# A change to a kernel

A Trainium2 kernel in Tile for eight cores. Each change is traced through the code before it is run; then its result is given, and at the end why.

## The inputs

From the reference program:

~~~python
D_MODEL = 1024
BATCH = 1
SEQ = 512
DEPTH = 1
PLE_DIM = 256
D_FF = 2816
GM_HEADS = 4
GM_HEAD_DIM = 128
GM_WIDTH = GM_HEADS * GM_HEAD_DIM
GM_CHUNK = 128
DN_HEADS = 4
DN_HEAD_DIM = 128
DN_WIDTH = DN_HEADS * DN_HEAD_DIM
DN_CHUNK = 64
N_DIR = 2
CONV_WIDTH = 5
MIX_WIDTH = GM_WIDTH + DN_WIDTH
EPS = 1e-6
SPLITS = (GM_WIDTH, 2 * GM_WIDTH, 2 * GM_WIDTH + 3 * DN_WIDTH, 2 * GM_WIDTH + 4 * DN_WIDTH,
          2 * GM_WIDTH + 4 * DN_WIDTH + N_DIR * DN_HEADS)
IN_COLS = 2 * GM_WIDTH + 4 * DN_WIDTH + 2 * N_DIR * DN_HEADS
kernel_name = 'hybrid_gmlp_gdn_macaron_encoder'
_drawn_inputs = setup_float32
def setup_float32(seed: int = 0) -> dict:
    key = jax.random.key(0)
    ks = jax.random.split(key, 32)
    f32 = jnp.float32
    L = DEPTH
    def nrm(i, shape, scale):
        return jax.random.normal(ks[i], shape, f32) * scale
    def gain(i, shape):
        return 1.0 + nrm(i, shape, 0.05)
    x = nrm(0, (BATCH, SEQ, D_MODEL), 1.0)
    p = nrm(1, (DEPTH, BATCH, SEQ, PLE_DIM), 1.0)
    a_log = jnp.log(jax.random.uniform(ks[13], (L, N_DIR, DN_HEADS), f32, 1.0, 16.0))
    dt = jnp.exp(jax.random.uniform(ks[14], (L, N_DIR, DN_HEADS), f32, math.log(1e-3), math.log(1e-1)))
    dt_bias = dt + jnp.log(-jnp.expm1(-dt))
    return {
        'x': x,
        'p': p,
        'ffn1_norm': gain(2, (L, D_MODEL)),
        'ffn1_w_gate': nrm(3, (L, D_MODEL, D_FF), D_MODEL ** -0.5),
        'ffn1_w_up': nrm(4, (L, D_MODEL, D_FF), D_MODEL ** -0.5),
        'ffn1_w_down': nrm(5, (L, D_FF, D_MODEL), D_FF ** -0.5),
        'mix_norm': gain(6, (L, D_MODEL)),
        'w_in': nrm(7, (L, D_MODEL, IN_COLS), D_MODEL ** -0.5),
        'gm_ln_g': gain(8, (L, GM_HEADS, GM_HEAD_DIM)),
        'gm_ln_b': nrm(9, (L, GM_HEADS, GM_HEAD_DIM), 0.02),
        'gm_ws': nrm(10, (L, GM_HEADS, GM_CHUNK, GM_CHUNK), GM_CHUNK ** -0.5),
        'gm_bs': 1.0 + nrm(11, (L, GM_HEADS, GM_CHUNK), 0.1),
        'dn_conv_w': nrm(12, (L, CONV_WIDTH, 3 * DN_WIDTH), CONV_WIDTH ** -0.5),
        'dn_a_log': a_log,
        'dn_dt_bias': dt_bias,
        'dn_out_norm': gain(15, (L, DN_HEAD_DIM)),
        'w_out': nrm(16, (L, MIX_WIDTH, D_MODEL), MIX_WIDTH ** -0.5),
        'ffn2_norm': gain(17, (L, D_MODEL)),
        'ffn2_w_gate': nrm(18, (L, D_MODEL, D_FF), D_MODEL ** -0.5),
        'ffn2_w_up': nrm(19, (L, D_MODEL, D_FF), D_MODEL ** -0.5),
        'ffn2_w_down': nrm(20, (L, D_FF, D_MODEL), D_FF ** -0.5),
        'ple_proj': nrm(21, (L, PLE_DIM, D_MODEL), PLE_DIM ** -0.5),
        'ple_norm': gain(22, (L, D_MODEL)),
        'ple_gate_norm': gain(23, (L, D_MODEL)),
        'ple_gate_w': nrm(24, (L, D_MODEL, D_MODEL), D_MODEL ** -0.5),
        'ple_gate_b': nrm(25, (L, D_MODEL), 0.02),
        'final_norm': gain(26, (D_MODEL,)),
    }
def setup_float32(seed=0):
    import zlib
    import numpy as np
    out = dict(_drawn_inputs(seed))
    spreads = {}
    factors = {'gm_ln_g': 3.47,
     'gm_ln_b': 8.0,
     'dn_out_norm': 3.674,
     'ffn2_norm': 3.811,
     'ple_norm': 10.168,
     'ple_gate_norm': 25.493,
     'ple_gate_b': 60.864}
    for name, (base, spread) in spreads.items():
        noise = np.random.default_rng([zlib.crc32(name.encode()), seed]).standard_normal(out[name].shape)
        drawn = base * np.exp(spread * noise) if base else spread * noise
        out[name] = __import__('jax').numpy.asarray(drawn.astype(out[name].dtype))
    for name, factor in factors.items():
        out[name] = (out[name] * factor).astype(out[name].dtype)
    return out
def setup_inputs():
    return {k: jnp.asarray(v).astype(jnp.bfloat16) for k, v in setup_float32(0).items()}
~~~

## The kernel

This version passes the check below. Parts that the changes do not touch are left out, as marked.

~~~python
import ml_dtypes
import numpy as np
import concourse.bass as bass
from concourse import mybir
AF = mybir.ActivationFunctionType
OP = mybir.AluOpType
BF = mybir.dt.bfloat16
F32 = mybir.dt.float32
I32 = mybir.dt.int32
GROUPS = [list(range(8))]
EPS = 1e-6
RB_MAGIC = 1597463007.0
def input_shard_spec():
    head = ("core_a", "core_b")
    every = ("core_a", "core_b", "hbm")
    return {
        "x": (None, every, None),
        "p": (None, None, every, None),
        "ffn1_w_gate": (None, None, every),
        "ffn1_w_up": (None, None, every),
        "ffn1_w_down": (None, every, None),
        "ffn2_w_gate": (None, None, every),
# ... lines 23 to 34 left out
        before = (i[:, None] <= i[None, :]) if d == 0 else (i[:, None] >= i[None, :])
# ... lines 36 to 48 left out
        def compact(m):
            return np.concatenate([m[0:64, 0:64], m[64:128, 64:128]], axis=0)
# ... lines 51 to 53 left out
        bts.append(np.concatenate(slots, axis=1))
# ... lines 55 to 62 left out
def kernel(tc, ins, outs):
# ... lines 64 to 68 left out
    NB = tb_np.shape[2]
# ... lines 70 to 72 left out
    tabc = nc.inline_tensor(cf_np, name="tabc")
    def after(dep, on):
        tc.add_manual_dep(
            dep.ins, on.ins.name,
            mybir.DependencyInfo(mybir.DependencyClass.Sync, mybir.DependencyReason.DATA),
            reason="order",
        )
    with tc.sbuf_pool(name="sb", bufs=1) as pool, tc.psum_pool(name="ps", bufs=8) as pp:
        cur = [pool]
        def T(name, shape, dt=BF, tag=None, bufs=None, pl=None):
            kw = {}
            if tag:
                kw = dict(tag=tag, bufs=bufs or 1)
            return (pl or cur[-1]).tile(shape, dt, name=name, **kw)
        def open_pool(name):
            cm = tc.tile_pool(name=name, bufs=1, reuse_waits="tile")
            cur.append(cm.__enter__())
            return cm
        def close_pool(cm):
            cur.pop()
            cm.__exit__(None, None, None)
        def PS(name, dt=F32):
            return pp.tile([128, 512 if dt == F32 else 1024], dt, name=name, tag="bank")
        V, S, G, PE, SY = nc.vector, nc.scalar, nc.gpsimd, nc.tensor, nc.sync
        every0 = [T(f"every0_{i}", [128, 8, 4, 64]) for i in range(2)]
        every1 = [T(f"every1_{i}", [128, 8, 4, 64]) for i in range(2)]
        every2 = every0
        gall = T("gall", [128, 8, 1, 16])
        PIECES = ((0, 4), (4, 2), (6, 2))
        rs1 = [T(f"rs1_{i}", [128, 8, n, 64]) for i, (_, n) in enumerate(PIECES)]
        rs2 = rs1
        yrecv = T("yrecv", [128, 8, 2, 64])
        shared = [*[t[:] for t in every0], *[t[:] for t in every1], gall[:], yrecv[:], *[t[:] for t in rs1]]
        with tc.collective(replica_groups=GROUPS, shared_outs=shared, sems=16) as cc, \
                tc.manual_schedule(engines={mybir.EngineType.Activation, mybir.EngineType.PE, mybir.EngineType.DVE, mybir.EngineType.Pool}):
            sem = iter(cc.sems)
            def gather(out, inp):
                s = next(sem)
                inc = cc.remote_dma_broadcast_einops(out, inp, remote_sem=s, repeat="R p a b -> S p R a b")
                cc.wait_inc(s, inc, acquire=[out])
            def alltoall(out, inp):
                s = next(sem)
                inc = cc.remote_dma_broadcast_einops(out, inp, remote_sem=s, rearrange="R p S a b -> S p R a b")
                cc.wait_inc(s, inc, acquire=[out])
# ... lines 117 to 128 left out
            def load_ffn(g_, u_, d_, which):
                r = []
                if g_ is not None:
                    r.append(SY.dma_start(out=g_[:], in_=ins[f"ffn{which}_w_gate"][0].rearrange("(k p) c -> p k c", p=128)))
                r.append(SY.dma_start(out=u_[:], in_=ins[f"ffn{which}_w_up"][0].rearrange("(k p) c -> p k c", p=128)))
                wd = ins[f"ffn{which}_w_down"][0]
                r.append(SY.dma_start(out=d_[:, 0:2, :], in_=wd[0:256, :].rearrange("(k p) c -> p k c", p=128)))
                r.append(SY.dma_start(out=d_[0:96, 2, :], in_=wd[256:352, :]))
                return r
# ... lines 138 to 147 left out
            LNEXP, EXPTANH, SILU, GELU = "natural_log_exp_and_others", "exp_and_others", "silu_and_others", "gelu_apprx_tanh_and_others"
            table = S.preload_act_table_set
            def newton(v, n, name, iters=2):
# ... lines 151 to 167 left out
                return y
            def rsqrt_act(src, n, scale, name):
                l = T(name + "_l", [128, n], F32)
                S.activation(l[:], src, AF.Ln, bias=epst[:], scale=scale)
                y = T(name + "_y", [128, n], F32)
                S.activation(y[:], l[:], AF.Exp, scale=-0.5)
                return y[:]
            def norm_T(parts, gcol, tag, out, before=None, wait=None, dest=None):
                sq = T("sq" + tag, [128, 8, 64])
                hg = T("hg" + tag, [128, 8, 64], F32)
                pn = PS("pn" + tag)
                def sums(d0, n):
                    for k in range(d0, d0 + n):
                        PE.matmul(pn[:, 0:64], ones[:], sq[:, k, :], start=k == 0, stop=k == 7)
                for i, (hp, d0, n) in enumerate(parts):
                    if before:
                        before(i)
                    if i == 1:
                        sums(*parts[0][1:])
                        if before:
                            before(2)
                    S.activation(sq[:, d0:d0 + n, :].rearrange("p k t -> p (k t)"), hp, AF.Square)
                    V.tensor_tensor(hg[:, d0:d0 + n, :], hp.rearrange("p (k t) -> p k t", k=n),
                                    gcol[:, d0:d0 + n].unsqueeze(2).to_broadcast([128, n, 64]), OP.mult)
                sums(*parts[1][1:])
                if wait:
                    wait()
                y = rsqrt_act(pn[:, 0:64], 64, 1.0 / 1024, "nn" + tag)
                G.tensor_tensor(out[:, 6:8, :], hg[:, 6:8, :], y.unsqueeze(1).to_broadcast([128, 2, 64]), OP.mult)
                r = V.tensor_tensor(out[:, 0:4, :], hg[:, 0:4, :], y.unsqueeze(1).to_broadcast([128, 4, 64]), OP.mult)
                if dest:
                    gather(dest[0][:], out[:, 0:4, :])
                V.tensor_tensor(out[:, 4:6, :], hg[:, 4:6, :], y.unsqueeze(1).to_broadcast([128, 2, 64]), OP.mult)
                if dest:
                    gather(dest[1][:], out[:, 4:8, :])
                return r
            def warm(rhs, n, tag):
                pwm = PS("warm" + tag)
                for i in range(n):
                    PE.matmul(pwm[:, 0:rhs.shape[-1]], ones[:], rhs, start=True, stop=True)
            def hilo(parts, tag):
                hi, lo = T("hi" + tag, [128, 512]), T("lo" + tag, [128, 512])
                for hp, d0, n in parts:
                    cs = slice(d0 * 64, (d0 + n) * 64)
                    S.activation(hi[:, cs], hp, AF.Copy)
                    V.tensor_tensor(lo[:, cs], hp, hi[:, cs], OP.subtract)
                return hi, lo
# ... lines 215 to 217 left out
            for dk in range(8):
                PE.matmul(px[dk // 4][:, dk % 4 * 64:(dk % 4 + 1) * 64], xown[:, dk * 128:(dk + 1) * 128], ident[0:64, 0:64], start=True, stop=True)
            pc0 = PS("pc0", BF)
            PE.transpose(pc0[:, 0:8], c0_r[:], ident[0:8, 0:8])
            col0 = T("col0", [128, 8], F32)
            V.tensor_copy(col0[:], pc0[:, 0:8])
            n0 = T("n0", [128, 8, 64])
            n0op = norm_T([(px[0][:, 0:256], 0, 4), (px[1][:, 0:256], 4, 4)], col0[:], "x", n0, dest=every0)
            table(SILU)
            for dm in load_ffn(None, w1u, w1d, 1):
                after(dm, n0op)
            cols_r = T("cols_r", [40, 128])
            SY.dma_start(out=cols_r[0:8, :], in_=ins["mix_norm"][0].rearrange("(k p) -> k p", p=128))
            SY.dma_start(out=cols_r[8:16, :], in_=ins["ffn2_norm"][0].rearrange("(k p) -> k p", p=128))
            SY.dma_start(out=cols_r[16:24, :], in_=ins["ple_gate_norm"][0].rearrange("(k p) -> k p", p=128))
            SY.dma_start(out=cols_r[24:25, :], in_=ins["dn_out_norm"][0:1, :])
# ... lines 234 to 250 left out
            cf = T("cf", [128, 256], F32)
            ws_r = T("ws_r", [128, 128])
            bs_r = T("bs_r", [1, 128])
            lng, lnb_ = T("lng", [128, 128]), T("lnb", [128, 128])
            pown = T("pown", [64, 256])
            identf = cf[:, 0:128]
            fcol, bcol = tf[:, 0:1], tf[:, 1:2]
            warm(n0[:].rearrange("p k t -> p (k t)"), 7, "0")
            colv = T("colv", [128, 40], F32)
            mixg, ffn2g, pleg, outn = colv[:, 0:8], colv[:, 8:16], colv[:, 16:24], colv[:, 24:25]
            diag = T("diag", [128, 15, 128])
            scf = T("scf", [128, 16], F32)
            ea = T("ea", [128, 8], F32)
            zp = [T(f"zp{j}", [128, 516]) for j in range(3)]
# ... lines 265 to 285 left out
            FFW = ((0, 128), (128, 128), (256, 96))
            def merge_tail(wg, wu, eng, tag, pl):
                wm = T("wm" + tag, [128, 8, 192], pl=pl)
                for o, w_, a, n in ((0, wg, 256, 64), (128, wg, 320, 32), (64, wu, 256, 64), (160, wu, 320, 32)):
                    eng.tensor_copy(wm[:, :, o:o + n], w_[:, :, a:a + n])
                return wm
            def ffn(mov, wg, wu, wd, wm, dests, tag, mid=None):
                hT = T("hT" + tag, [128, 3, 512])
                SG = lambda i: T(f"sg{tag}{i}", [128, 512], F32, tag="sg", bufs=3, pl=pool)
                pgs = [PS(f"pg{tag}{f}") for f in range(2)]
                for kh in range(2):
                    for f in range(2):
                        for k in range(4 * kh, 4 * kh + 4):
                            PE.matmul(pgs[f][:], wg[:, k, f * 128:(f + 1) * 128], mov(k, 0, 8), start=k == 0, stop=k == 7)
                sgs = [SG(0), SG(1)]
                for f in range(2):
                    S.activation(sgs[f][:], pgs[f][:], AF.Silu)
                pA, pB, sA = PS("pA" + tag), PS("pB" + tag), SG(2)
                if mid:
                    mid()
                for k in range(8):
                    PE.matmul(pA[:], wm[:, k, 0:128], mov(k, 0, 8), start=k == 0, stop=k == 7)
                S.activation(sA[64:128, :], pA[0:64, :], AF.Silu)
                V.tensor_tensor(hT[0:64, 2, :], sA[64:128, :], pA[64:128, :], OP.mult)
                for k in range(8):
                    for hf in range(2):
                        PE.matmul(pB[hf * 64:(hf + 1) * 64, 0:256], wm[:, k, 128:192], mov(k, 4 * hf, 4 * hf + 4), start=k == 0, stop=k == 7)
                for hf in range(2):
                    S.activation(sA[hf * 64 + 32:hf * 64 + 64, 0:256], pB[hf * 64:hf * 64 + 32, 0:256], AF.Silu)
                    V.tensor_tensor(hT[64:96, 2, hf * 256:(hf + 1) * 256], sA[hf * 64 + 32:hf * 64 + 64, 0:256], pB[hf * 64 + 32:hf * 64 + 64, 0:256], OP.mult)
                table(LNEXP)
                for f in range(2):
                    pu = PS(f"pu{tag}{f}")
                    for k in range(8):
                        PE.matmul(pu[:], wu[:, k, f * 128:(f + 1) * 128], mov(k, 0, 8), start=k == 0, stop=k == 7)
                    V.tensor_tensor(hT[:, f, :], sgs[f][:], pu[:], OP.mult)
                snds = [T(f"snd{tag}{piece}", [128, 8, n, 64], tag=f"snd{piece}", pl=pool) for piece, (_, n) in enumerate(PIECES)]
                pds = {}
                def down(dk, fs):
                    if dk not in pds:
                        pds[dk] = PS(f"pd{tag}{dk}")
                    for f in fs:
                        m = FFW[f][1]
                        PE.matmul(pds[dk][:], wd[0:m, f, dk * 128:(dk + 1) * 128], hT[0:m, f, :], start=f == 0, stop=f == 1)
                for dk in range(3):
                    down(dk, (0, 2))
                for piece, (d0, n) in enumerate(PIECES):
                    for q in range(n):
                        dk = d0 + q
                        down(dk, (1,) if dk < 3 else (0, 2, 1))
                        src = pds[dk][:].rearrange("p (s t) -> p s t", s=8)
                        if q % 2:
                            ev = S.activation(snds[piece][:, :, q, :], src, AF.Copy)
                        else:
                            V.tensor_copy(snds[piece][:, :, q, :], src)
                    alltoall(dests[piece][:], snds[piece][:])
                return ev
            def reduce_piece(recv, prs, piece):
                d0, n = PIECES[piece]
                pr, o = prs[d0 // 4], (d0 % 4) * 64
                for r in range(8):
                    PE.matmul(pr[:, o:o + n * 64], halfid[:], recv[piece][:, r, :, :].rearrange("p a b -> p (a b)"),
                              start=False, stop=r == 7, skip_group_check=True)
            def reduce_norm(recv, prs, gcol, tag, out, wrhs, nw2, dest):
                parts = [(prs[0][:, 0:256], 0, 4), (prs[1][:, 0:256], 4, 4)]
                norm_T(parts, gcol, tag, out, lambda i: reduce_piece(recv, prs, i),
                       (lambda: warm(wrhs, nw2, "s" + tag)) if nw2 else None, dest)
                return parts
            cur.pop()
            wm1 = merge_tail(w1g, w1u, V, "1", p1pool)
            lastev = ffn(lambda k, a, b: every0[k // 4][:, a:b, k % 4, :], w1g, w1u, w1d, wm1, rs1, "a", setup1)
            close_pool(p1)
            plate = open_pool("plate")
            w2g, w2u, w2d = T("w2g", [128, 8, 352]), T("w2u", [128, 8, 352]), T("w2d", [128, 3, 1024])
            wout, plew, gw = T("wout", [128, 8, 1024]), T("plew", [128, 2, 1024]), T("gw", [128, 8, 1024])
            plen, fin = T("plen", [128, 512]), T("fin", [128, 512])
            gb_r = T("gb_r", [1, 1024])
            cur.append(pool)
            mids = []
            for j, off in ((3, 512), (4, 0)):
                mids.append(SY.dma_start(out=wz[:, j, :, :], in_=wi[:, :, bass.ds(head * 128 + off, 128)]))
            mids.append(SY.dma_start(out=cf[:], in_=tabc[:, :]))
            mids.append(SY.dma_start(out=ws_r[:], in_=ins["gm_ws"][0, 0]))
            mids.append(SY.dma_start(out=bs_r[:], in_=ins["gm_bs"][0]))
            mids.append(SY.dma_start(out=lng[:], in_=ins["gm_ln_g"][0].partition_broadcast(128).rearrange("p o d -> p (o d)")))
            mids.append(SY.dma_start(out=lnb_[:], in_=ins["gm_ln_b"][0].partition_broadcast(128).rearrange("p o d -> p (o d)")))
            mids.append(SY.dma_start(out=pown[:], in_=ins["p"][0, 0]))
            for dm in mids:
                after(dm, lastev)
            pr1 = [PS("pr1a"), PS("pr1b")]
            for dk in range(8):
                PE.matmul(pr1[dk // 4][:, dk % 4 * 64:(dk % 4 + 1) * 64], xown[:, dk * 128:(dk + 1) * 128], ident[0:64, 0:64],
                          start=dk % 4 == 0, stop=False, skip_group_check=True)
            S.activation(ea[:], scf[:, 0:8], AF.Exp)
            n1 = T("n1", [128, 8, 64])
            h1p = reduce_norm(rs1, pr1, mixg, "m", n1, None, 0, every1)
            pw = PS("pw", BF)
            PE.transpose(pw[:, 0:128], ws_r[:], ident)
            pab = PS("pab")
            for hf in range(2):
                for k in range(8):
                    PE.matmul(pab[hf * 64:(hf + 1) * 64, 0:16], n1[:, k, :], wab16[:, k, :], start=k == 0, stop=k == 7)
            ab = T("ab", [128, 16], F32)
            V.tensor_tensor(ab[:, 0:8], pab[:, 0:8], scf[:, 8:16], OP.add)
# ... lines 390 to 401 left out
            ghl = T("ghl", [128, 1, 16])
            V.tensor_copy(ghl[:, 0, :], gv16[:])
            V.tensor_tensor(ghl[64:128, 0, :], gv16[64:128, :], ghl[64:128, 0, :], OP.subtract)
            gather(gall[:], ghl[:])
            table(EXPTANH)
            h1hi, h1lo = hilo(h1p, "1")
            V.tensor_copy(wsT[:], pw[:, 0:128])
            warm(n1[:].rearrange("p k t -> p (k t)"), 3, "1")
            og = T("og", [128, 256], F32)
            pm = open_pool("pm")
            pz = {}
            def zproj(j, ks):
                if j not in pz:
                    pz[j] = [PS(f"pz{j}a"), PS(f"pz{j}b")]
                for k in ks:
                    for hf in range(2):
                        PE.matmul(pz[j][hf][:, 0:256], wz[:, j, k, :], every1[k // 4][:, 4 * hf:4 * hf + 4, k % 4, :], start=k == 0, stop=k == 7)
            def zevac(j):
                r = V.tensor_copy(zp[j][:, 2:258], pz[j][0][:, 0:256])
                S.activation(zp[j][:, 258:514], pz[j][1][:, 0:256], AF.Copy)
                return r
            rows, pcv = [None] * 3, [None] * 3
            def conv(j, cs):
                if pcv[j] is None:
                    pcv[j] = PS(f"pcv{j}")
# ... lines 427 to 431 left out
            def silu2(j):
                rows[j] = T(f"rows{j}", [128, 4, 128])
                tw = T("tw", [128, 512], F32, tag="tw", bufs=2)
                S.activation(tw[:], pcv[j][:], AF.Tanh, scale=0.5)
                V.scalar_tensor_tensor(rows[j][:].rearrange("p c d -> p (c d)"), tw[:], 1.0, pcv[j][:], OP.add, OP.mult)
            def l2(r, nm):
                ss = l2_acts(r, nm)
                return l2_rest(r, nm, ss)
            def l2_acts(r, nm):
                jk = T("l2j" + nm, [128, 128], F32)
                ss = T("l2r" + nm, [128, 4], F32)
                for c in (2, 3):
                    S.activation(jk[:], r[:, c, :], AF.Square, accum_out=ss[:, c:c + 1])
                return ss
            def l2_rest(r, nm, ss):
# ... lines 447 to 452 left out
                return v[:]
            def b4(col4):
                return col4.unsqueeze(2).to_broadcast([128, 4, 128])
            def scale4(out, in_, col4):
                for c in range(4):
                    V.tensor_scalar(out[:, c, :], in_[:, c, :], col4[:, c:c + 1], None, OP.mult)
# ... lines 459 to 501 left out
            def dexp(dst, pe):
                for c in range(4):
                    S.activation(dst[:, c, :], pe[:, c * 128:(c + 1) * 128], AF.Exp, bias=ngc[:, c:c + 1])
# ... lines 505 to 540 left out
            def lev(l):
                return tb[:, 896 + l * 64:896 + (l + 1) * 64].unsqueeze(1).to_broadcast([128, 4, 64])
            D1, D2, D0 = T("D1", [128, 4, 64]), T("D2", [128, 4, 64]), T("D0", [128, 4, 64])
            V.scalar_tensor_tensor(D2[:], DTc[:], -1.0, lev(1), OP.mult, OP.mult)
            V.scalar_tensor_tensor(D1[:], DTc[:], -1.0, lev(0), OP.mult, OP.mult)
            zevac(2)
            V.scalar_tensor_tensor(D0[:], pdb[:, 512:768].rearrange("p (c m) -> p c m", c=4), -1.0, lev(6), OP.mult, OP.mult)
            dexp(DT, pe1)
            zg = T("zg", [128, 256], F32)
            S.activation(zg[:], pzg[:, 0:256], AF.Tanh, scale=0.5)
            V.scalar_tensor_tensor(og[:], zg[:], 1.0, pzg[:, 0:256], OP.add, OP.mult)
            G.tensor_scalar(og[:], og[:], hout[:], None, OP.mult)
            table(GELU)
            pv = PS("pv")
            def f_pv(c):
                for k in range(8):
                    PE.matmul(pv[:, c * 128:(c + 1) * 128], n2h[:, k, 2 * c:2 * c + 2, :].rearrange("p s t -> p (s t)"), wz[:, 3, k, :], start=k == 0, stop=k == 7)
            f_pv(0)
# ... lines 559 to 579 left out
            QKT = T("QKT", [128, 4, 128])
# ... lines 581 to 585 left out
            def bank(nm):
                if nm not in banks:
                    banks[nm] = PS(nm)
                return banks[nm]
            tws = {}
            def f_tw(j):
                rows[j] = T(f"rows{j}", [128, 4, 128])
                tws[j] = T("tw", [128, 512], F32, tag="tw", bufs=2)
                S.activation(tws[j][:], pcv[j][:], AF.Tanh, scale=0.5)
            def f_rows(j):
                V.scalar_tensor_tensor(rows[j][:].rearrange("p c d -> p (c d)"), tws[j][:], 1.0, pcv[j][:], OP.add, OP.mult)
            def f_rv():
                G.tensor_tensor(R[:, :, 0:128], rows[2][:], b4(hbeta[:]), OP.mult)
            def f_gl():
                V.tensor_scalar(hbeta[:], beta, 0.5, None, OP.mult)
                V.tensor_scalar(gl12[:, 2:3], gl[:, 2:3], bcol, None, OP.mult)
                V.tensor_scalar(gl12[:, 3:4], gl[:, 1:2], bcol, None, OP.mult)
                V.scalar_tensor_tensor(gl12[:, 0:1], gl[:, 1:2], fcol, gl12[:, 2:3], OP.mult, OP.add)
                V.scalar_tensor_tensor(gl12[:, 1:2], gl[:, 2:3], fcol, gl12[:, 3:4], OP.mult, OP.add)
            hbeta, gl12 = T("hbeta", [128, 4], F32), T("gl12", [128, 4], F32)
            def f_gv():
                S.activation(gv[:], pv[:, 0:256], AF.Gelu_apprx_tanh)
            def f_pkk():
                for c in range(4):
                    cs = slice(c * 128, (c + 1) * 128)
                    PE.matmul(bank("pkk")[:, cs], knT[:, cs], knT[:, cs], start=True, stop=True)
            def f_d7():
                for c in range(4):
                    PE.transpose(pdb[:, c * 128:(c + 1) * 128], DT7[:, c, :], ident)
                S.activation(D7[:].rearrange("p c m -> p (c m)"), pdb[:, 0:512], AF.Copy)
            def f_n7():
                V.scalar_tensor_tensor(N7[:], bank("pkk")[:].rearrange("p (c m) -> p c m", c=4), -1.0, D7[:], OP.mult, OP.mult)
            def f_stats():
                for c in range(2):
                    bst = T(f"bst{c}", [128, 6], F32)
                    V.bn_stats(bst[:], gv[:, c * 128:(c + 1) * 128])
                    V.bn_aggr(mv[:, c, :], bst[:])
                V.tensor_scalar(lr[:], mv[:, :, 1], EPS, None, OP.add)
                G.tensor_tensor(lr[:], lr[:], nhalf[:, 0:2], OP.pow)
            def f_ln():
                for c in range(2):
                    V.tensor_scalar(vt[:, c, :], gv[:, c * 128:(c + 1) * 128], mv[:, c, 0:1], lr[:, c:c + 1], OP.subtract, OP.mult)
                G.tensor_tensor(vt[:], vt[:], lng[:].unsqueeze(1).to_broadcast([128, 2, 128]), OP.mult)
                G.tensor_tensor(vln[:], vt[:], lnb_[:].unsqueeze(1).to_broadcast([128, 2, 128]), OP.add)
            def f_puu(ks):
                for k in ks:
                    PE.matmul(bank("puu")[:, 0:256], wz[:, 4, k, :], n2h[:, k, :, :], start=k == 0, stop=k == 7)
            def f_kd():
                V.tensor_scalar(kdf[:], kd[:], fcol, None, OP.mult)
                V.tensor_scalar(kdb[:], kd[:], bcol, None, OP.mult)
            qs = {}
            def f_qa():
                jk = T("l2jq", [128, 128], F32)
                ss = qs["ss"] = T("l2rq", [128, 4], F32)
                for c in range(4):
                    S.activation(jk[:], rows[1][:, c, :], AF.Square, accum_out=ss[:, c:c + 1])
            def f_qb():
                ss, v = qs["ss"], T("l2vq", [128, 4], F32)
                V.tensor_scalar(ss[:], ss[:], 4 * EPS, None, OP.add)
                G.tensor_tensor(v[:], ss[:], nhalf[:], OP.pow)
                qs["rq"] = v[:]
            def f_qn():
                V.tensor_scalar(rqs[:], qs["rq"], 128.0 ** -0.5, None, OP.mult)
                scale4(dQ, idq, rqs[:])
                V.tensor_tensor(rqe[:], rqs[:], eG, OP.mult)
            def zevac_s(j):
                for hf in range(2):
                    S.activation(zp[j][:, 2 + 256 * hf:258 + 256 * hf], pz[j][hf][:, 0:256], AF.Copy)
            def f_pq():
                for c in range(4):
                    PE.matmul(bank("pq")[:, c * 128:(c + 1) * 128], rows[1][:, c, :], dQ[:, c, :], start=True, stop=True)
                S.activation(qnT[:], bank("pq")[:], AF.Copy)
            def f_pqk():
                for c in range(4):
                    cs = slice(c * 128, (c + 1) * 128)
                    PE.matmul(bank("pqk")[:, cs], knT[:, cs], qnT[:, cs], start=True, stop=True)
                V.tensor_tensor(QKT[:], bank("pqk")[:].rearrange("p (c m) -> p c m", c=4), DT[:], OP.mult)
            def z1(*ks):
                return lambda: zproj(1, ks)
            def call(f, *a):
                return lambda: f(*a)
            fa = {2: (z1(0, 1), f_kd, f_gl),
                  3: (z1(4, 5), call(f_rows, 2), f_rv),
                  4: (call(conv, 1, (0, 1)), f_n7),
                  5: (call(f_puu, range(4)), call(f_rows, 1)),
                  6: (f_stats,)}
            fb = {2: (z1(2, 3), f_gv, call(f_tw, 2)),
                  3: (z1(6, 7), call(zevac_s, 1), f_pkk, f_d7),
                  4: (call(conv, 1, (2, 3)), call(f_tw, 1)),
                  5: (call(f_puu, range(4, 8)), f_qa),
                  6: (f_qb,)}
            CH = ((0, 3), (1, 2))
            hvs = [slice(hf * 64, (hf + 1) * 64) for hf in range(2)]
            XY = [XY1[:, :, 0:4:3, :], XY1[:, :, 1:3, :]]
            for l in range(2, 7):
                P = [None, None]
                p2s = [None, None]
# ... lines 683 to 692 left out
                for s_ in range(2):
# ... lines 694 to 701 left out
                    if l < 6:
                        V.tensor_tensor(XYn[:], p24, XY[s_], OP.add)
                    else:
                        V.tensor_tensor(XYn[:, 1], p24[:, 1], XY[s_][:, 1], OP.add)
                    XY[s_] = XYn[:]
                for fn in fb[l]:
                    fn()
            f_qn()
            tRs, ZTs = [None, None], [None, None]
            for s_ in range(2):
                pt = PS(f"pt{s_}")
                pZ = PS(f"pZ{s_}")
                PE.matmul(pZ[:, 0:256], ident, idq[:, 0:2, :].rearrange("p c m -> p (c m)"), start=True, stop=False, skip_group_check=True)
                for i, c in enumerate(CH[s_]):
                    for hs in hvs:
# ... lines 717 to 722 left out
                if s_ == 0:
                    V.tensor_copy(ZT[:].rearrange("p c m -> p (c m)"), pZ[:, 0:256])
                    S.activation(tR[:].rearrange("p c d -> p (c d)"), pt[:], AF.Copy)
                else:
                    S.activation(ZT[:].rearrange("p c m -> p (c m)"), pZ[:, 0:256], AF.Copy)
                    V.tensor_copy(tR[:].rearrange("p c d -> p (c d)"), pt[:])
            f_ln()
            un = [T(f"un{s_}", [128, 2, 2, 128]) for s_ in range(2)]
            for s_ in range(2):
                pu = PS(f"sol{s_}")
                for i in range(2):
                    PE.matmul(pu[:, i * 256:(i + 1) * 256], ZTs[s_][:, i, :], tRs[s_][:, i, :], start=True, stop=True)
                if s_ == 0:
                    S.activation(un[s_][:].rearrange("p c j d -> p (c j d)"), pu[:], AF.Copy)
                else:
                    V.tensor_copy(un[s_][:].rearrange("p c j d -> p (c j d)"), pu[:])
            f_pq()
            for c in range(4):
                S.activation(dE[:, c, :], idq[:, c, :], AF.Copy, scale=rqe[:, c:c + 1])
            where = {0: (0, 0), 3: (0, 1), 1: (1, 0), 2: (1, 1)}
            def uc(c):
                return un[where[c][0]][:, where[c][1], 0, :]
            def nwc(c):
                return un[where[c][0]][:, where[c][1], 1, :]
            pst = PS("pst")
            PE.matmul(pst[:, 0:128], kdf[:, 0, :], uc(0), start=True, stop=False)
# ... lines 749 to 752 left out
            AT = T("AT", [128, 2, 128])
# ... lines 754 to 761 left out
            def step(nm, i, s_in, cf_, cb_):
                ps_ = PS(nm)
                o = ps_[:, 0:128]
                PE.matmul(o, kdf[:, cf_, :], uc(cf_), start=True, stop=False)
                PE.matmul(o, kdb[:, cb_, :], uc(cb_), start=False, stop=False)
                PE.matmul(o, AT[:, i, :], s_in[:], start=False, stop=True)
                so = T(nm + "s", [128, 128])
                S.activation(so[:], o, AF.Copy)
                return so
            s2 = step("st2", 0, s1, 1, 2)
            pQ = PS("pQ")
            QF, QB = T("QF", [128, 3, 128]), T("QB", [128, 3, 128])
            for c in (1, 2, 0, 3):
                cs = slice(c * 128, (c + 1) * 128)
                PE.matmul(pQ[:, cs], rows[1][:, c, :], dE[:, c, :], start=True, stop=False)
                PE.matmul(pQ[:, cs], nwc(c), QKT[:, c, :], start=False, stop=True)
            psv = PS("psv")
            for c in range(2):
                cs = slice(c * 128, (c + 1) * 128)
                PE.matmul(psv[:, cs], vln[:, c, :], wsT[:], start=True, stop=False)
                PE.matmul(psv[:, cs], onerow[:], bs_r[:], start=False, stop=True)
            V.tensor_scalar(QF[:].rearrange("p c m -> p (c m)"), pQ[:, 128:512], fcol, None, OP.mult)
            s3 = step("st3", 1, s2, 2, 1)
            V.tensor_scalar(QB[:].rearrange("p c m -> p (c m)"), pQ[:, 0:384], bcol, None, OP.mult)
            poi, poo = PS("poi"), PS("poo")
            for c in (1, 2):
                cs = slice((c - 1) * 128, c * 128)
                PE.matmul(poi[:, cs], uc(c), QKT[:, c, :], start=True, stop=False)
                PE.matmul(poi[:, cs], (s1 if c == 1 else s2)[:], QF[:, c - 1, :], start=False, stop=False)
                PE.matmul(poi[:, cs], (s2 if c == 1 else s1)[:], QB[:, c, :], start=False, stop=True)
            for i, c in enumerate((0, 3)):
                cs = slice(i * 128, (i + 1) * 128)
                PE.matmul(poo[:, cs], uc(c), QKT[:, c, :], start=True, stop=False)
                PE.matmul(poo[:, cs], s3[:], QB[:, 0, :] if c == 0 else QF[:, 2, :], start=False, stop=True)
            V.tensor_tensor(ysend[:, bass.ds(dirn * 4, 4), 1, :], gu[:].rearrange("p (s t) -> p s t", s=4),
                            psv[:, 0:256].rearrange("p (s t) -> p s t", s=4), OP.mult)
            V.tensor_copy(ysend[:, 2:6, 0, :], poi[:, 0:256].rearrange("p (s t) -> p s t", s=4))
            S.activation(ysend[:].rearrange("p (c e) j t -> p c e j t", e=2)[:, 0:4:3, :, 0, :],
                         poo[:, 0:256].rearrange("p (c e t) -> p c e t", c=2, e=2), AF.Copy)
            table(LNEXP)
            alltoall(yrecv[:], ysend[:])
            close_pool(pm)
            pf = open_pool("pf")
            late = []
            late.append(SY.dma_start(out=wout[:], in_=ins["w_out"][0].rearrange("(k p) c -> p k c", p=128)))
            late += load_ffn(w2g, w2u, w2d, 2)
            late.append(SY.dma_start(out=plew[:], in_=ins["ple_proj"][0].rearrange("(k p) c -> p k c", p=128)))
            late.append(SY.dma_start(out=gw[:], in_=ins["ple_gate_w"][0].rearrange("(k p) c -> p k c", p=128)))
# ... lines 810 to 842 left out
            V.tensor_tensor(ydn[:].rearrange("p h t -> p (h t)"), oog[:], orr, OP.mult)
            def wo(part, i):
                for dk in range(4 * i, 4 * i + 4):
                    for kt in range(4 * part, 4 * part + 4):
                        rhs = ygm[:, kt, :] if kt < 4 else ydn[:, kt - 4, :]
                        PE.matmul(ph[i][:, dk % 4 * 64:(dk % 4 + 1) * 64], wout[:, kt, dk * 128:(dk + 1) * 128], rhs,
                                  start=False, stop=kt == 7, skip_group_check=True)
            wo(0, 0)
            wo(0, 1)
            n2 = T("n2", [128, 8, 64])
            php = [(ph[0][:, 0:256], 0, 4), (ph[1][:, 0:256], 4, 4)]
            norm_T(php, ffn2g, "f", n2, lambda i: wo(1, i) if i < 2 else None, dest=every2)
            table(SILU)
            h2hi, h2lo = hilo(php, "2")
            warm(n2[:].rearrange("p k t -> p (k t)"), 7, "2")
            ej, es = T("er_j", [128, 512], F32), T("er_s", [128, 1], F32)
            S.activation(ej[:], pe_[:], AF.Square, accum_out=es[:])
            pes = PS("pes")
            PE.matmul(pes[:, 0:1], cf[:, 128:256], es[:], start=True, stop=True)
            ev, er = T("er_v", [128, 1], F32), T("er_y", [128, 1], F32)
            V.tensor_scalar(ev[:], pes[:, 0:1], 1.0 / 1024, EPS, OP.mult, OP.add)
            G.tensor_tensor(er[:], ev[:], nhalf[:, 0:1], OP.pow)
            eh = T("eh", [128, 512], F32)
            V.tensor_scalar(eh[:], pe_[:], er[:], 0.5, OP.mult, OP.mult)
            G.tensor_tensor(eh[:], eh[:], plen[:], OP.mult)
            ffn(lambda k, a, b: every2[k // 4][:, a:b, k % 4, :], w2g, w2u, w2d, wm2, rs2, "b")
            pr2 = [PS("pr2a"), PS("pr2b")]
            for i in range(2):
                PE.matmul(pr2[i][:, 0:256], ident, h2hi[:, i * 256:(i + 1) * 256], start=True, stop=False, skip_group_check=True)
                PE.matmul(pr2[i][:, 0:256], ident, h2lo[:, i * 256:(i + 1) * 256], start=False, stop=False, skip_group_check=True)
            n3 = T("n3", [128, 8, 64])
            h3p = reduce_norm(rs2, pr2, pleg, "p", n3, h2hi[:], 4, None)
            table(EXPTANH)
            h3hi, h3lo = hilo(h3p, "3")
            pgt, ph3 = [PS("pgta"), PS("pgtb")], [PS("ph3a"), PS("ph3b")]
            def gate(i):
                for k in range(8):
                    for hf in range(2):
                        PE.matmul(pgt[i][hf * 64:(hf + 1) * 64, 0:256], n3[:, k, :], gw[:, k, hf * 512 + i * 256:hf * 512 + (i + 1) * 256], start=k == 0, stop=False)
                for hf in range(2):
                    PE.matmul(pgt[i][hf * 64:(hf + 1) * 64, 0:256], onerow[:, 0:64], gb_r[:, hf * 512 + i * 256:hf * 512 + (i + 1) * 256], start=False, stop=True)
# ... lines 884 to 921 left out
~~~

## The check

Each version is built for the chip and then run in the instruction-level simulator with its race detector on. The run must end, and the outputs must be finite and agree with the reference within bounds. A version can fail by a data race, a semaphore race, a deadlock, NaN or inf, wrong values, a read of memory that it has not written, or a refusal by the build. The simulator fills memory that was never written with NaN and refuses most reads of bytes that still belong to an earlier tile. Tile gives a tile its slot at its first write; tiles of one tag take their slots in the order in which the code first writes them, while other ready work may be reordered; a deadlock over slots is found when the kernel is built.

## Change 1, to the kernel above

~~~diff
--- before.py
+++ after.py
@@ -222,7 +222,7 @@
             col0 = T("col0", [128, 8], F32)
             V.tensor_copy(col0[:], pc0[:, 0:8])
             n0 = T("n0", [128, 8, 64])
-            n0op = norm_T([(px[0][:, 0:256], 0, 4), (px[1][:, 0:256], 4, 4)], col0[:], "x", n0, dest=every0)
+            n0op = norm_T([(px[0][:, 0:256], 0, 4), (px[1][:, 0:256], 4, 4)], col0[:], "x", n0, dest=every0, wait=lambda: warm(ones[:], 12, "j"))
             table(SILU)
             for dm in load_ffn(None, w1u, w1d, 1):
                 after(dm, n0op)
@@ -255,7 +255,7 @@
             pown = T("pown", [64, 256])
             identf = cf[:, 0:128]
             fcol, bcol = tf[:, 0:1], tf[:, 1:2]
-            warm(n0[:].rearrange("p k t -> p (k t)"), 7, "0")
+            warm(n0[:].rearrange("p k t -> p (k t)"), 5, "0")
             colv = T("colv", [128, 40], F32)
             mixg, ffn2g, pleg, outn = colv[:, 0:8], colv[:, 8:16], colv[:, 16:24], colv[:, 24:25]
             diag = T("diag", [128, 15, 128])
@@ -301,8 +301,6 @@
                 for f in range(2):
                     S.activation(sgs[f][:], pgs[f][:], AF.Silu)
                 pA, pB, sA = PS("pA" + tag), PS("pB" + tag), SG(2)
-                if mid:
-                    mid()
                 for k in range(8):
                     PE.matmul(pA[:], wm[:, k, 0:128], mov(k, 0, 8), start=k == 0, stop=k == 7)
                 S.activation(sA[64:128, :], pA[0:64, :], AF.Silu)
@@ -314,6 +312,8 @@
                     S.activation(sA[hf * 64 + 32:hf * 64 + 64, 0:256], pB[hf * 64:hf * 64 + 32, 0:256], AF.Silu)
                     V.tensor_tensor(hT[64:96, 2, hf * 256:(hf + 1) * 256], sA[hf * 64 + 32:hf * 64 + 64, 0:256], pB[hf * 64 + 32:hf * 64 + 64, 0:256], OP.mult)
                 table(LNEXP)
+                if mid:
+                    mid()
                 for f in range(2):
                     pu = PS(f"pu{tag}{f}")
                     for k in range(8):
@@ -348,9 +348,9 @@
                               start=False, stop=r == 7, skip_group_check=True)
             def reduce_norm(recv, prs, gcol, tag, out, wrhs, nw2, dest):
                 parts = [(prs[0][:, 0:256], 0, 4), (prs[1][:, 0:256], 4, 4)]
-                norm_T(parts, gcol, tag, out, lambda i: reduce_piece(recv, prs, i),
-                       (lambda: warm(wrhs, nw2, "s" + tag)) if nw2 else None, dest)
-                return parts
+                r = norm_T(parts, gcol, tag, out, lambda i: reduce_piece(recv, prs, i),
+                           (lambda: warm(wrhs, nw2, "s" + tag)) if nw2 else None, dest)
+                return parts, r
             cur.pop()
             wm1 = merge_tail(w1g, w1u, V, "1", p1pool)
             lastev = ffn(lambda k, a, b: every0[k // 4][:, a:b, k % 4, :], w1g, w1u, w1d, wm1, rs1, "a", setup1)
@@ -364,12 +364,6 @@
             mids = []
             for j, off in ((3, 512), (4, 0)):
                 mids.append(SY.dma_start(out=wz[:, j, :, :], in_=wi[:, :, bass.ds(head * 128 + off, 128)]))
-            mids.append(SY.dma_start(out=cf[:], in_=tabc[:, :]))
-            mids.append(SY.dma_start(out=ws_r[:], in_=ins["gm_ws"][0, 0]))
-            mids.append(SY.dma_start(out=bs_r[:], in_=ins["gm_bs"][0]))
-            mids.append(SY.dma_start(out=lng[:], in_=ins["gm_ln_g"][0].partition_broadcast(128).rearrange("p o d -> p (o d)")))
-            mids.append(SY.dma_start(out=lnb_[:], in_=ins["gm_ln_b"][0].partition_broadcast(128).rearrange("p o d -> p (o d)")))
-            mids.append(SY.dma_start(out=pown[:], in_=ins["p"][0, 0]))
             for dm in mids:
                 after(dm, lastev)
             pr1 = [PS("pr1a"), PS("pr1b")]
@@ -378,9 +372,16 @@
                           start=dk % 4 == 0, stop=False, skip_group_check=True)
             S.activation(ea[:], scf[:, 0:8], AF.Exp)
             n1 = T("n1", [128, 8, 64])
-            h1p = reduce_norm(rs1, pr1, mixg, "m", n1, None, 0, every1)
-            pw = PS("pw", BF)
-            PE.transpose(pw[:, 0:128], ws_r[:], ident)
+            h1p, n1op = reduce_norm(rs1, pr1, mixg, "m", n1, n0[:].rearrange("p k t -> p (k t)"), 3, every1)
+            nmid = len(mids)
+            mids.append(SY.dma_start(out=cf[:], in_=tabc[:, :]))
+            mids.append(SY.dma_start(out=ws_r[:], in_=ins["gm_ws"][0, 0]))
+            mids.append(SY.dma_start(out=bs_r[:], in_=ins["gm_bs"][0]))
+            mids.append(SY.dma_start(out=lng[:], in_=ins["gm_ln_g"][0].partition_broadcast(128).rearrange("p o d -> p (o d)")))
+            mids.append(SY.dma_start(out=lnb_[:], in_=ins["gm_ln_b"][0].partition_broadcast(128).rearrange("p o d -> p (o d)")))
+            mids.append(SY.dma_start(out=pown[:], in_=ins["p"][0, 0]))
+            for dm in mids[nmid:]:
+                after(dm, n1op)
             pab = PS("pab")
             for hf in range(2):
                 for k in range(8):
@@ -405,8 +406,7 @@
             gather(gall[:], ghl[:])
             table(EXPTANH)
             h1hi, h1lo = hilo(h1p, "1")
-            V.tensor_copy(wsT[:], pw[:, 0:128])
-            warm(n1[:].rearrange("p k t -> p (k t)"), 3, "1")
+            warm(n1[:].rearrange("p k t -> p (k t)"), 5, "1")
             og = T("og", [128, 256], F32)
             pm = open_pool("pm")
             pz = {}
@@ -546,10 +546,6 @@
             zevac(2)
             V.scalar_tensor_tensor(D0[:], pdb[:, 512:768].rearrange("p (c m) -> p c m", c=4), -1.0, lev(6), OP.mult, OP.mult)
             dexp(DT, pe1)
-            zg = T("zg", [128, 256], F32)
-            S.activation(zg[:], pzg[:, 0:256], AF.Tanh, scale=0.5)
-            V.scalar_tensor_tensor(og[:], zg[:], 1.0, pzg[:, 0:256], OP.add, OP.mult)
-            G.tensor_scalar(og[:], og[:], hout[:], None, OP.mult)
             table(GELU)
             pv = PS("pv")
             def f_pv(c):
@@ -597,7 +593,6 @@
             def f_rv():
                 G.tensor_tensor(R[:, :, 0:128], rows[2][:], b4(hbeta[:]), OP.mult)
             def f_gl():
-                V.tensor_scalar(hbeta[:], beta, 0.5, None, OP.mult)
                 V.tensor_scalar(gl12[:, 2:3], gl[:, 2:3], bcol, None, OP.mult)
                 V.tensor_scalar(gl12[:, 3:4], gl[:, 1:2], bcol, None, OP.mult)
                 V.scalar_tensor_tensor(gl12[:, 0:1], gl[:, 1:2], fcol, gl12[:, 2:3], OP.mult, OP.add)
@@ -622,15 +617,21 @@
                     V.bn_aggr(mv[:, c, :], bst[:])
                 V.tensor_scalar(lr[:], mv[:, :, 1], EPS, None, OP.add)
                 G.tensor_tensor(lr[:], lr[:], nhalf[:, 0:2], OP.pow)
-            def f_ln():
+            def f_ln_v():
                 for c in range(2):
                     V.tensor_scalar(vt[:, c, :], gv[:, c * 128:(c + 1) * 128], mv[:, c, 0:1], lr[:, c:c + 1], OP.subtract, OP.mult)
+            def f_ln_g():
                 G.tensor_tensor(vt[:], vt[:], lng[:].unsqueeze(1).to_broadcast([128, 2, 128]), OP.mult)
                 G.tensor_tensor(vln[:], vt[:], lnb_[:].unsqueeze(1).to_broadcast([128, 2, 128]), OP.add)
             def f_puu(ks):
                 for k in ks:
                     PE.matmul(bank("puu")[:, 0:256], wz[:, 4, k, :], n2h[:, k, :, :], start=k == 0, stop=k == 7)
+            def f_ws():
+                pw = PS("pw", BF)
+                PE.transpose(pw[:, 0:128], ws_r[:], ident)
+                S.activation(wsT[:], pw[:, 0:128], AF.Copy)
             def f_kd():
+                V.tensor_scalar(hbeta[:], beta, 0.5, None, OP.mult)
                 V.tensor_scalar(kdf[:], kd[:], fcol, None, OP.mult)
                 V.tensor_scalar(kdb[:], kd[:], bcol, None, OP.mult)
             qs = {}
@@ -664,16 +665,16 @@
                 return lambda: zproj(1, ks)
             def call(f, *a):
                 return lambda: f(*a)
-            fa = {2: (z1(0, 1), f_kd, f_gl),
+            fa = {2: (z1(0, 1), f_kd),
                   3: (z1(4, 5), call(f_rows, 2), f_rv),
-                  4: (call(conv, 1, (0, 1)), f_n7),
-                  5: (call(f_puu, range(4)), call(f_rows, 1)),
-                  6: (f_stats,)}
+                  4: (f_pkk, f_d7),
+                  5: (call(conv, 1, (2, 3)), f_n7),
+                  6: (call(f_puu, range(4, 8)), call(f_tw, 1), call(f_rows, 1))}
             fb = {2: (z1(2, 3), f_gv, call(f_tw, 2)),
-                  3: (z1(6, 7), call(zevac_s, 1), f_pkk, f_d7),
-                  4: (call(conv, 1, (2, 3)), call(f_tw, 1)),
-                  5: (call(f_puu, range(4, 8)), f_qa),
-                  6: (f_qb,)}
+                  3: (z1(6, 7), call(zevac_s, 1)),
+                  4: (call(conv, 1, (0, 1)), f_stats),
+                  5: (call(f_puu, range(4)), f_ws),
+                  6: (f_qa,)}
             CH = ((0, 3), (1, 2))
             hvs = [slice(hf * 64, (hf + 1) * 64) for hf in range(2)]
             XY = [XY1[:, :, 0:4:3, :], XY1[:, :, 1:3, :]]
@@ -706,7 +707,6 @@
                     XY[s_] = XYn[:]
                 for fn in fb[l]:
                     fn()
-            f_qn()
             tRs, ZTs = [None, None], [None, None]
             for s_ in range(2):
                 pt = PS(f"pt{s_}")
@@ -726,7 +726,9 @@
                 else:
                     S.activation(ZT[:].rearrange("p c m -> p (c m)"), pZ[:, 0:256], AF.Copy)
                     V.tensor_copy(tR[:].rearrange("p c d -> p (c d)"), pt[:])
-            f_ln()
+            f_qb()
+            f_ln_v()
+            f_qn()
             un = [T(f"un{s_}", [128, 2, 2, 128]) for s_ in range(2)]
             for s_ in range(2):
                 pu = PS(f"sol{s_}")
@@ -737,8 +739,9 @@
                 else:
                     V.tensor_copy(un[s_][:].rearrange("p c j d -> p (c j d)"), pu[:])
             f_pq()
-            for c in range(4):
-                S.activation(dE[:, c, :], idq[:, c, :], AF.Copy, scale=rqe[:, c:c + 1])
+            G.tensor_tensor(dE[:], idq[:], b4(rqe[:]), OP.mult)
+            f_ln_g()
+            f_gl()
             where = {0: (0, 0), 3: (0, 1), 1: (1, 0), 2: (1, 1)}
             def uc(c):
                 return un[where[c][0]][:, where[c][1], 0, :]
@@ -769,10 +772,10 @@
                 S.activation(so[:], o, AF.Copy)
                 return so
             s2 = step("st2", 0, s1, 1, 2)
-            pQ = PS("pQ")
+            pQa, pQb = PS("pQa"), PS("pQb")
             QF, QB = T("QF", [128, 3, 128]), T("QB", [128, 3, 128])
-            for c in (1, 2, 0, 3):
-                cs = slice(c * 128, (c + 1) * 128)
+            for c, pQ, i in ((1, pQa, 0), (2, pQa, 1), (0, pQb, 0), (3, pQb, 1)):
+                cs = slice(i * 128, (i + 1) * 128)
                 PE.matmul(pQ[:, cs], rows[1][:, c, :], dE[:, c, :], start=True, stop=False)
                 PE.matmul(pQ[:, cs], nwc(c), QKT[:, c, :], start=False, stop=True)
             psv = PS("psv")
@@ -780,9 +783,11 @@
                 cs = slice(c * 128, (c + 1) * 128)
                 PE.matmul(psv[:, cs], vln[:, c, :], wsT[:], start=True, stop=False)
                 PE.matmul(psv[:, cs], onerow[:], bs_r[:], start=False, stop=True)
-            V.tensor_scalar(QF[:].rearrange("p c m -> p (c m)"), pQ[:, 128:512], fcol, None, OP.mult)
+            V.tensor_scalar(QF[:, 0:2, :].rearrange("p c m -> p (c m)"), pQa[:, 0:256], fcol, None, OP.mult)
+            V.tensor_scalar(QB[:, 1:3, :].rearrange("p c m -> p (c m)"), pQa[:, 0:256], bcol, None, OP.mult)
             s3 = step("st3", 1, s2, 2, 1)
-            V.tensor_scalar(QB[:].rearrange("p c m -> p (c m)"), pQ[:, 0:384], bcol, None, OP.mult)
+            S.activation(QB[:, 0, :], pQb[:, 0:128], AF.Copy, scale=bcol)
+            S.activation(QF[:, 2, :], pQb[:, 128:256], AF.Copy, scale=fcol)
             poi, poo = PS("poi"), PS("poo")
             for c in (1, 2):
                 cs = slice((c - 1) * 128, c * 128)
@@ -798,8 +803,12 @@
             V.tensor_copy(ysend[:, 2:6, 0, :], poi[:, 0:256].rearrange("p (s t) -> p s t", s=4))
             S.activation(ysend[:].rearrange("p (c e) j t -> p c e j t", e=2)[:, 0:4:3, :, 0, :],
                          poo[:, 0:256].rearrange("p (c e t) -> p c e t", c=2, e=2), AF.Copy)
+            alltoall(yrecv[:], ysend[:])
+            zg = T("zg", [128, 256], F32)
+            S.activation(zg[:], pzg[:, 0:256], AF.Tanh, scale=0.5)
+            V.scalar_tensor_tensor(og[:], zg[:], 1.0, pzg[:, 0:256], OP.add, OP.mult)
+            G.tensor_scalar(og[:], og[:], hout[:], None, OP.mult)
             table(LNEXP)
-            alltoall(yrecv[:], ysend[:])
             close_pool(pm)
             pf = open_pool("pf")
             late = []
@@ -851,27 +860,28 @@
             wo(0, 1)
             n2 = T("n2", [128, 8, 64])
             php = [(ph[0][:, 0:256], 0, 4), (ph[1][:, 0:256], 4, 4)]
-            norm_T(php, ffn2g, "f", n2, lambda i: wo(1, i) if i < 2 else None, dest=every2)
+            norm_T(php, ffn2g, "f", n2, lambda i: wo(1, i) if i < 2 else None, dest=every2, wait=lambda: warm(h1hi[:], 4, "sf"))
             table(SILU)
             h2hi, h2lo = hilo(php, "2")
-            warm(n2[:].rearrange("p k t -> p (k t)"), 7, "2")
-            ej, es = T("er_j", [128, 512], F32), T("er_s", [128, 1], F32)
-            S.activation(ej[:], pe_[:], AF.Square, accum_out=es[:])
-            pes = PS("pes")
-            PE.matmul(pes[:, 0:1], cf[:, 128:256], es[:], start=True, stop=True)
-            ev, er = T("er_v", [128, 1], F32), T("er_y", [128, 1], F32)
-            V.tensor_scalar(ev[:], pes[:, 0:1], 1.0 / 1024, EPS, OP.mult, OP.add)
-            G.tensor_tensor(er[:], ev[:], nhalf[:, 0:1], OP.pow)
+            warm(n2[:].rearrange("p k t -> p (k t)"), 6, "2")
             eh = T("eh", [128, 512], F32)
-            V.tensor_scalar(eh[:], pe_[:], er[:], 0.5, OP.mult, OP.mult)
-            G.tensor_tensor(eh[:], eh[:], plen[:], OP.mult)
-            ffn(lambda k, a, b: every2[k // 4][:, a:b, k % 4, :], w2g, w2u, w2d, wm2, rs2, "b")
+            def ple_norm():
+                ej, es = T("er_j", [128, 512], F32), T("er_s", [128, 1], F32)
+                S.activation(ej[:], pe_[:], AF.Square, accum_out=es[:])
+                pes = PS("pes")
+                PE.matmul(pes[:, 0:1], cf[:, 128:256], es[:], start=True, stop=True)
+                ev, er = T("er_v", [128, 1], F32), T("er_y", [128, 1], F32)
+                V.tensor_scalar(ev[:], pes[:, 0:1], 1.0 / 1024, EPS, OP.mult, OP.add)
+                G.tensor_tensor(er[:], ev[:], nhalf[:, 0:1], OP.pow)
+                V.tensor_scalar(eh[:], pe_[:], er[:], 0.5, OP.mult, OP.mult)
+                G.tensor_tensor(eh[:], eh[:], plen[:], OP.mult)
+            ffn(lambda k, a, b: every2[k // 4][:, a:b, k % 4, :], w2g, w2u, w2d, wm2, rs2, "b", ple_norm)
             pr2 = [PS("pr2a"), PS("pr2b")]
             for i in range(2):
                 PE.matmul(pr2[i][:, 0:256], ident, h2hi[:, i * 256:(i + 1) * 256], start=True, stop=False, skip_group_check=True)
                 PE.matmul(pr2[i][:, 0:256], ident, h2lo[:, i * 256:(i + 1) * 256], start=False, stop=False, skip_group_check=True)
             n3 = T("n3", [128, 8, 64])
-            h3p = reduce_norm(rs2, pr2, pleg, "p", n3, h2hi[:], 4, None)
+            h3p, _ = reduce_norm(rs2, pr2, pleg, "p", n3, h2hi[:], 4, None)
             table(EXPTANH)
             h3hi, h3lo = hilo(h3p, "3")
             pgt, ph3 = [PS("pgta"), PS("pgtb")], [PS("ph3a"), PS("ph3b")]
~~~

### Trace

1. The diff, in order.
   - `norm_T(..."x"...)` gains a `wait`: twelve matmuls into new bank tile `warmj`. Warm "0" goes from 7 to 5.
   - `ffn`: `mid()` moves below `table(LNEXP)`.
   - `reduce_norm` returns `(parts, r)`.
   - Six loads (`cf`, `ws_r`, `bs_r`, `lng`, `lnb_`, `pown`) move behind `n1op`. The "m" norm gets three warms that read `n0`.
   - `pw`/`wsT` move into `f_ws`.
   - The `zg`/`og` block moves behind `alltoall(yrecv...)`, so `pzg` lives longer.
   - `hbeta` moves to `f_kd`; `f_ln` splits in two; `fa`/`fb` are rearranged.
   - `f_qb`, `f_qn` and `f_gl` move later; `dE` goes from ScalarE to GpSimd.
   - `pQ` becomes `pQa` and `pQb`.
   - FFN 2 gets `ple_norm` as `mid`, and norm "f" gets a warm on `h1hi`.

2. Warms. `warm` writes `pwm[:, 0:rhs.shape[-1]]`. `ones[:]` serves as a 128-row stationary operand, and `n0` and `h1hi` give 512 columns, one 2 KiB bank. At "x" the tiles are px0, px1, pc0, pnx and warmj, five of eight. `warmsm` joins pr1a, pr1b and pnm: four. No warm bank has a reader, so each frees after its last matmul.

3. Is `n0` still allocated at the "m" norm, after `close_pool(p1)`? Where `p1` opens is left out. The bare `cur.pop()` before `wm1` shows that something was pushed above `p1`, and `hT` then falls into `p1`. The `plate` sequence has the same shape: open, weight tiles, `cur.append(pool)`. Tiles made after `n0` in the same stretch (`cf`, `colv`, `zp`) outlive `p1`, so they likely sit in `pool`. `n0` does too if the push precedes it; the line is not shown. This stays a residual doubt. `h1hi` is made after the printed `cur.append(pool)` and before `pm`, so its life is certain.

4. `mid` in FFN 1. The body of `setup1` is left out. It runs earlier than the reduce in both versions. At the new point pgs have been read into `sgs`, and pA and pB are drained by ScalarE and VectorE instructions already issued, so any bank it asks for frees without later work. Of its products, `scf` and `colv` are first read outside `setup1` at `ea` and `mixg`, after `ffn` returns.

5. Late loads. Does anything between the old and new place read the six tiles? Between them stand the `pr1` matmuls (`xown`, `ident`), the `ea` activation and `reduce_norm`; none touches them. The first printed readers are `f_ws`, `psv`, `f_ln_g` and `pes`, all later in the trace, so each read follows its write. `n1op` is the VectorE multiply into `out[:, 0:4, :]`, which needs none of those loads; the added edge makes no cycle. `mids[nmid:]` picks exactly the six.

6. Level schedule, run by hand, taking fa before fb in a level (the calls to fa are left out).
   - l=2: zproj k 0,1; `f_kd` writes `hbeta`; then k 2,3, `gv`, tanh of pcv2.
   - l=3: k 4,5; `f_rows(2)`; `f_rv` reads `hbeta`, written at l=2; k 6,7; `zevac_s(1)`.
   - l=4: `f_pkk`, `f_d7`; then conv 1 on (0,1), and `f_stats` reads `gv` from l=2.
   - l=5: conv 1 on (2,3); `f_n7` reads pkk and `D7` from l=4; `f_puu` k 0..3 with start at k=0; `f_ws`.
   - l=6: `f_puu` k 4..7 with stop at 7; `f_tw(1)`, `f_rows(1)`; `f_qa` reads `rows[1]`.
   
   Every producer precedes its consumer. `N7` arrives one level later than before; its reader is in left-out lines, so nothing more is claimed.

7. Banks with `pzg` held to the end. At l=2: pzg, pv, pcv2, pdb, pz1a, pz1b make six, leaving two for the level's own tiles. Do those need three at once? Their lines are partly left out; `P` and `p2s` hold two chains. A product tile evacuated before the next stage gives its slot back by VectorE or ScalarE work that does not depend on later PE work, so two slots suffice for such a chain. At l=3 the count is five until `f_rows(2)`; at l=4 pzg, pdb, pkk, pcv1; at l=5 pzg, pkk, pcv1, puu, pw; at l=6 pzg, pcv1, puu. After the loop, pzg and puu with pt0, pZ0, pt1, pZ1 are six, and sol0 and sol1 make eight. The l=2 trip is the tight one.

8. Tail banks. At most pzg, puu, pQa, pQb, psv, st3 and then poi, poo: eight even without crediting the reads of pQa and pQb. pst and st2 are released by the copies into `s1` and `s2`, both earlier than these. No slot waits on the late `zg` read.

9. Q split. `pQa` holds c=1,2 and `pQb` holds c=0,3. Old QF was chunks 1,2,3: new `QF[:, 0:2]` from pQa and `QF[:, 2]` from `pQb[:, 128:256]` agree. Old QB was 0,1,2: `QB[:, 0]` from `pQb[:, 0:128]`, `QB[:, 1:3]` from pQa. `poi` at c=1 takes `QF[:, 0]`, `QB[:, 1]`; at c=2 `QF[:, 1]`, `QB[:, 2]`; `poo` takes `QB[:, 0]` and `QF[:, 2]`. VectorE alone reads pQa and ScalarE alone reads pQb, so the bank-collision rule of the Trainium skill's "PSUM — Partial Sum Buffer" meets no new reader pair. A `[128,1]` scale on ACTIVATE is legal by its ScalarE page.

10. Moved q work. `f_qb` adds on VectorE and raises on GpSimd; `f_qn` reads `rq` and writes `dQ`, `rqe`; `f_pq` reads `dQ`. The new GpSimd `dE` reads only SBUF tiles `idq` and `rqe`, with `b4(rqe[:])` spread to [128,4,128], so the ban on GpSimd in PSUM is not touched. `dE` is read at pQ. `f_ln_v` writes `vt`, `f_ln_g` makes `vln` before psv. `f_gl` precedes `AT`, the place its values would serve; the reader of `gl12` is left out. No queue cycle appears: GpSimd waits only on earlier VectorE work.

11. Late `zg`. Tanh under the GELU table: `f_tw` already runs Tanh there, in the level loop. `zg` is made while `pm` is open, and `og` in `pool`; the reading multiply of `og` comes after. The order of `next(sem)` is unchanged, as `alltoall(yrecv...)` only passes a table load.

12. `ple_norm`. pe_ stays live with at most pgs, pA, pB, pes: six. Square under LNEXP is what `norm_T` does. PE reaches the pes matmul after all of pB's matmuls, ScalarE squares after pB's Silu, so es arrives. `eh` is written before its readers after FFN 2. `h3p, _` unpacks the new pair, and `h1p, n1op` the other.

13. Weighing. No printed line shows a fault. The riskiest new access is the read of `n0` after `p1` closes, which the `cur` stack around `cur.pop()` supports without proving; next is the bank count of eight at l=2. The forecast is that the version passes, a slot deadlock being the likeliest failure otherwise.

Verdict before the run: it passes the check (chance of passing: 77 in 100).

### Result

The version passed the check.

## Why change 1 passed

A near version read memory that it had not written, or went out of bounds:

~~~text
concourse.bass_interp.WorkerFailure: Worker process crashed during simulation: 1 (exit code 1), 2 (exit code 1), 3 (exit code 1), 4 (exit code 1), 5 (exit code 1), 6 (exit code 1), 7 (exit code 1), 8 (exit code 1)
Worker 1 raised RuntimeError: Attempt to read data for sbuf tensor hbeta_863 (id: 137) accessed memory that's uninitialized
(The other workers' errors are in this exception's `raised`, and on stderr.)
~~~

From that version to this one:

~~~diff
--- before.py
+++ after.py
@@ -594,5 +594,4 @@
                 G.tensor_tensor(R[:, :, 0:128], rows[2][:], b4(hbeta[:]), OP.mult)
             def f_gl():
-                V.tensor_scalar(hbeta[:], beta, 0.5, None, OP.mult)
                 V.tensor_scalar(gl12[:, 2:3], gl[:, 2:3], bcol, None, OP.mult)
                 V.tensor_scalar(gl12[:, 3:4], gl[:, 1:2], bcol, None, OP.mult)
@@ -633,4 +632,5 @@
                 S.activation(wsT[:], pw[:, 0:128], AF.Copy)
             def f_kd():
+                V.tensor_scalar(hbeta[:], beta, 0.5, None, OP.mult)
                 V.tensor_scalar(kdf[:], kd[:], fcol, None, OP.mult)
                 V.tensor_scalar(kdb[:], kd[:], bcol, None, OP.mult)
~~~

The most fragile spot is `hbeta`. Its only printed reader is `f_rv`, `G.tensor_tensor(R[:, :, 0:128], rows[2][:], b4(hbeta[:]), OP.mult)`, which `fa[3]` calls at level 3. Its only printed writer is `V.tensor_scalar(hbeta[:], beta, 0.5, None, OP.mult)`.

In the kernel before the change that writer stood in `f_gl`, which `fa[2]` called at level 2, so it preceded the read. The change takes `f_gl` out of `fa[2]` and calls it after `f_pq()` and `f_ln_g()`, behind the whole level loop. `f_kd` stays in `fa[2]`, and the writer now stands there, so the write is still issued one level before `f_rv`, and Tile orders the GpSimd read behind the VectorE write.

The near version kept the writer inside the moved `f_gl`. `f_rv` then came before any write, so no earlier write existed for Tile to order the read behind. Its message names the tensor: "Attempt to read data for sbuf tensor hbeta_863 (id: 137) accessed memory that's uninitialized". The two versions differ only in where that one line stands.

The deciding rule comes from the code's trace order and the message: a read such as that of `hbeta` by the GpSimd multiply in `f_rv` must follow a write of those bytes, and Tile's tracking cannot order a read behind a write issued later.

On a chip. No chip run of this version is shown, and a pass in the simulator leaves that open.

The trace in hindsight. The forecast was right. Step 6 decided it: "`f_kd` writes `hbeta`" at l=2 and "`f_rv` reads `hbeta`, written at l=2" match `fa[2]` and `fa[3]`. One sentence of step 10 is false: "GpSimd waits only on earlier VectorE work" leaves out that `f_ln_g` also reads `lng` and `lnb_`, which DMAs write. Those DMAs are issued earlier too, so the step's conclusion stands.

Steps 3, 4 and 7 leaned on left-out lines: where `p1` opens, the body of `setup1`, and the banks of the level's own tiles. The pass settles the doubts in steps 3 and 7: in the simulator `n0` was still readable at the "m" norm, and when the kernel was built the banks at l=2 did not deadlock. Step 13 ranked those two above `hbeta`, which step 6 had already closed.

To carry over. When a helper call is moved later in a Tile kernel, list every tile the helper writes and check that each reader is still issued after a write, through the tables of callbacks as well.
